# A change to a kernel

A Trainium2 kernel in raw Bass. Each change is traced through the code before it is run; then its result is given, and at the end why.

## The inputs

From the reference program:

~~~python
D_MODEL = 1024
BATCH = 1
SEQ = 1024
DEPTH = 1
GRID_W = 64
CTX_LEN = 256
RET_HEADS = 4
RET_DV = D_MODEL // (2 * RET_HEADS)
RET_DK = RET_DV // 2
HG_HEADS = 4
HG_DV = D_MODEL // (2 * HG_HEADS)
HG_DK = HG_DV
RET_QK_W = RET_HEADS * RET_DK
RET_V_W = RET_HEADS * RET_DV
HG_K_W = HG_HEADS * HG_DK
HG_V_W = HG_HEADS * HG_DV
PROJ_WIDTHS = (RET_QK_W, RET_QK_W, RET_V_W, RET_V_W, HG_K_W, HG_K_W, HG_K_W, HG_V_W, HG_V_W)
PROJ_W = sum(PROJ_WIDTHS)
CHUNK = 64
ROPE_BASE = 10000.0
EPS = 1e-6
N_EXPERTS = 32
TOP_K = 4
D_FF = D_MODEL
SWIGLU_LIMIT = 7.0
SWIGLU_ALPHA = 1.702
MOE_BLOCK = 128
kernel_name = "hybrid_retention_hgrn2_moe_dit"
_drawn_inputs = setup_inputs
def setup_inputs(seed: int = 0) -> dict:
    key = jax.random.key(seed)
    ks = jax.random.split(key, 20)
    f32 = jnp.float32
    sd = D_MODEL ** -0.5
    nrm = lambda k, s: jax.random.normal(k, s, f32)
    return {
        "x": nrm(ks[0], (BATCH, SEQ, D_MODEL)),
        "c": nrm(ks[1], (BATCH, D_MODEL)),
        "ctx": nrm(ks[2], (BATCH, CTX_LEN, D_MODEL)),
        "c_ctx": nrm(ks[3], (D_MODEL,)),
        "w_ada": nrm(ks[4], (DEPTH, D_MODEL, 6 * D_MODEL)) * sd,
        "b_ada": nrm(ks[5], (DEPTH, 6 * D_MODEL)) * 0.02,
        "norm_mix_w": 1.0 + 0.02 * nrm(ks[6], (DEPTH, D_MODEL)),
        "norm_ffn_w": 1.0 + 0.02 * nrm(ks[7], (DEPTH, D_MODEL)),
        "w_in": nrm(ks[8], (DEPTH, D_MODEL, PROJ_W)) * sd,
        "w_out": nrm(ks[9], (DEPTH, D_MODEL, D_MODEL)) * sd,
        "hg_lb": nrm(ks[10], (DEPTH + 1, 2, HG_K_W)) * 0.5,
        "hg_norm_w": 1.0 + 0.02 * nrm(ks[11], (DEPTH, HG_DV)),
        "router_w": nrm(ks[12], (DEPTH, D_MODEL, N_EXPERTS)) * sd,
        "router_b": nrm(ks[13], (DEPTH, N_EXPERTS)) * 0.01,
        "w1": nrm(ks[14], (DEPTH, N_EXPERTS, D_MODEL, 2 * D_FF)) * sd,
        "b1": nrm(ks[15], (DEPTH, N_EXPERTS, 2 * D_FF)) * 0.02,
        "w2": nrm(ks[16], (DEPTH, N_EXPERTS, D_FF, D_MODEL)) * (D_FF ** -0.5),
        "b2": nrm(ks[17], (DEPTH, N_EXPERTS, D_MODEL)) * 0.02,
        "norm_final_w": 1.0 + 0.02 * nrm(ks[18], (D_MODEL,)),
    }
def setup_inputs(seed=0):
    import zlib
    import numpy as np
    out = dict(_drawn_inputs(seed))
    spreads = {}
    factors = {'hg_lb': 2.714,
     'hg_norm_w': 2.982,
     'router_b': 2.855,
     'b1': 6.587,
     'b2': 8.0,
     'norm_final_w': 2.874}
    for name, (base, spread) in spreads.items():
        noise = np.random.default_rng([zlib.crc32(name.encode()), seed]).standard_normal(out[name].shape)
        drawn = base * np.exp(spread * noise) if base else spread * noise
        out[name] = jnp.asarray(drawn.astype(out[name].dtype))
    for name, factor in factors.items():
        out[name] = (out[name] * factor).astype(out[name].dtype)
    return out
~~~

## The kernel

This version passes the check below. Parts that the changes do not touch are left out, as marked.

~~~python
from contextlib import ExitStack
import numpy as np
import concourse.bass as bass
from concourse import mybir
F32 = mybir.dt.float32
F32R = mybir.dt.float32r
U32 = mybir.dt.uint32
I32 = mybir.dt.int32
ALU = mybir.AluOpType
ACT = mybir.ActivationFunctionType
AX = mybir.AxisListType
P = 128
D = 1024
KT = D // P
CTX, SEQ = 256, 1024
CT, LT = CTX // P, SEQ // P
NT = CT + LT
# ... lines 18 to 22 left out
NE = 32
# ... lines 24 to 29 left out
SLOTS = 4
WSLOT = 2048
# ... lines 32 to 34 left out
def constants():
    p = np.arange(P)
    f = np.float32
    out = {"ident": np.eye(P, dtype=f)}
# ... lines 39 to 57 left out
    out["earlier"] = (s < q).astype(f)
# ... lines 59 to 75 left out
    def wait(self, n=None):
# ... lines 77 to 100 left out
def modulate(nc, m, dram, keep):
    with ExitStack() as ctx:
        t = Machine(nc, ctx)
        xt = t.sb("xt", [P, NT, D])
        acc = t.sb("acc", [P, 4 * D])
        rows = t.sb("rows", [48, P])
        cols = t.sb("cols", [P, 48])
        sc = t.sb("sc", [P, 2, KT])
        scs = t.sb("scs", [P, 2, KT])
        square = t.sb("square", [P, D])
        ms = t.sb("ms", [P, NT])
        rstd = t.sb("rstd", [P, NT])
# ... lines 113 to 116 left out
        arow = t.sb("arow", [1, 4 * D])
        tp = [t.ps(f"tp{i}") for i in range(4)]
        pa = t.ps("pa")
        pr = [t.ps(f"pr{i}") for i in range(2)]
        x_in = [t.sem(f"x_in{i}") for i in range(NT)]
        c_in = t.sem("c_in")
        acc_in = t.sem("acc_in")
        zeroed = t.sem("zeroed")
        squared = t.sem("squared")
        ms_ready = t.sem("ms_ready")
        root_ready = t.sem("root_ready")
        normed = t.sem("normed")
        turned = t.sem("turned")
# ... lines 130 to 134 left out
        ada_cols = t.sem("ada_cols")
        dve = t.sem("mod_dve")
        acc_done = t.sem("acc_done")
        row_summed = t.sem("row_summed")
        row_ready = t.sem("row_ready")
        row_out = t.sem("row_out")
        lb_part = t.sem("lb_part")
        slots, landed, released = keep["slots"], keep["landed"], keep["released"]
        uT, lb, oml = keep["uT"], keep["lb"], keep["oml"]
        ident = keep["ident"]
        ctx.callback(t.clear)
        block = ctx.enter_context(nc.Block())
        @block.sync
        def _(sp):
            sp.dma_start(dram["lists"], dram["empty_lists"]).then_inc(keep["emptied"], 16)
            sp.dma_start(dram["sum"][SEQ:, :], dram["spare_rows"]).then_inc(keep["emptied"], 16)
            sp.dma_start(ident[:], dram["ident"]).then_inc(keep["const_in"], 16)
            sp.dma_start(rows[0:16, :], dram["b_ada"][0, 0:2 * D].rearrange("(r p) -> r p", p=P)).then_inc(c_in, 16)
            sp.dma_start(rows[16:24, :], dram["norm_mix_w"][0].rearrange("(r p) -> r p", p=P)).then_inc(c_in, 16)
            sp.dma_start(rows[24:40, :], dram["hg_lb"].rearrange("a b (r p) -> (a b r) p", p=P)).then_inc(c_in, 16)
            sp.dma_start(sc[:, 0, :], dram["c"][0].rearrange("(p k) -> p k", k=KT)).then_inc(c_in, 16)
            sp.dma_start(sc[:, 1, :], dram["c_ctx"].rearrange("(p k) -> p k", k=KT)).then_inc(c_in, 16)
            sp.wait_ge(zeroed, 1)
            sp.dma_start(acc[0:1, :], dram["b_ada"][0:1, 2 * D:]).then_inc(acc_in, 16)
            for i in range(NT):
                src = dram["ctx"][0] if i < CT else dram["x"][0]
                r = i if i < CT else i - CT
                sp.dma_start(xt[:, i, :], src[r * P:(r + 1) * P, :]).then_inc(x_in[i], 16)
            wa = dram["w_ada"][0].rearrange("(p k) n -> p k n", k=KT)
            for n in range(3 * KT):
                g, k = n // KT, n % KT
                if n >= SLOTS:
                    sp.wait_ge(released[n % SLOTS], n // SLOTS)
                sp.dma_start(slots[n % SLOTS][:], wa[:, k, g * WSLOT:(g + 1) * WSLOT]).then_inc(landed[n % SLOTS], 16)
            sp.wait_ge(row_ready, 8)
            sp.dma_start(dram["ada_rows"], arow[:]).then_inc(row_out, 16)
            sp.wait_ge(row_out, 16)
        @block.scalar
        def _(act):
            act.wait_ge(c_in, 80)
            act.activation(scs[:], sc[:], ACT.Sigmoid).then_inc(silu_part, 1)
# ... lines 176 to 178 left out
            for i in range(NT):
                act.wait_ge(x_in[i], 16)
                if i:
                    act.wait_ge(squared, i)
                act.activation(square[:], xt[:, i, :], ACT.Square, accum_out=ms[:, i:i + 1]).then_inc(squared, 1)
            act.wait_ge(ms_ready, 1)
            act.activation(rstd[:], ms[:], ACT.Sqrt).then_inc(root_ready, 1)
            for i in range(NT):
                for b in range(2):
                    n = 2 * i + b
                    act.wait_ge(turned, n + 1)
                    act.activation(uT[:, 4 * b:4 * b + 4, i * P:(i + 1) * P], tp[n % 4][:].rearrange("p (k t) -> p k t", k=4), ACT.Copy).then_inc(evacuated, 1)
        @block.vector
        def _(v):
            c = Steps(v, dve)
            v.memset(acc[:], 0.0).then_inc(zeroed, 1)
            v.memset(ones[:], 1.0).then_inc(zeroed, 1)
            v.wait_ge(silu_part, 1)
            v.tensor_tensor(sc[:], sc[:], scs[:], ALU.mult).then_inc(s_ready, 1)
            v.wait_ge(cols_turned, 1)
            v.tensor_copy(cols[:, 0:40], pa[:, 64:104]).then_inc(cols_ready, 1)
# ... lines 200 to 202 left out
            v.tensor_scalar(oml[:], lb[:], -1.0, 1.0, ALU.mult, ALU.add).then_inc(keep["lb_ready"], 1)
            v.wait_ge(squared, NT)
            v.tensor_scalar(ms[:], ms[:], 1.0 / D, EPS, ALU.mult, ALU.add).then_inc(ms_ready, 1)
            v.wait_ge(root_ready, 1)
            c.link(v.reciprocal(rstd[:], rstd[:]))
            for i in range(NT):
                v.tensor_scalar(xt[:, i, :], xt[:, i, :], rstd[:, i:i + 1], None, ALU.mult).then_inc(normed, 1)
            v.wait_ge(ada_cols, 1)
            pv = pa[:, 0:32].rearrange("p (j b) -> p j b", b=2)
            bias = cols[:, 0:16]
            c.link(v.tensor_tensor(bcol[:], pv[:, 0:8, :], bias[:, 0:8].unsqueeze(2).to_broadcast((P, 8, 2)), ALU.add))
            c.link(v.tensor_tensor(acol[:], pv[:, 8:16, :], bias[:, 8:16].unsqueeze(2).to_broadcast((P, 8, 2)), ALU.add))
            c.link(v.tensor_scalar(acol[:], acol[:], 1.0, None, ALU.add))
            c.link(v.tensor_tensor(acol[:], acol[:], cols[:, 16:24].unsqueeze(2).to_broadcast((P, 8, 2)), ALU.mult))
            v.wait_ge(evacuated, 2 * NT)
            for k in range(KT):
                for b, (a, z) in enumerate([(CTX, N), (0, CTX)]):
                    v.tensor_scalar(uT[:, k, a:z], uT[:, k, a:z], acol[:, k, b:b + 1], bcol[:, k, b:b + 1], ALU.mult, ALU.add).then_inc(keep["u_ready"], 1)
            v.wait_ge(acc_in, 16)
            for n in range(KT, 3 * KT):
                g, k = n // KT - 1, n % KT
                v.wait_ge(landed[n % SLOTS], 16 * (n // SLOTS + 1))
                if k:
                    v.wait_ge(released[(n - 1) % SLOTS], (n - 1) // SLOTS + 1)
                a = acc[:, g * WSLOT:(g + 1) * WSLOT]
                v.scalar_tensor_tensor(a, slots[n % SLOTS][:], sc[:, 0, k:k + 1], a, ALU.mult, ALU.add).then_inc(released[n % SLOTS], 1)
            for j in range(8):
                v.wait_ge(row_summed, j + 1)
                v.tensor_copy(arow[:, j * 512:(j + 1) * 512], pr[j % 2][0:1, :]).then_inc(row_ready, 1)
        @block.tensor
        def _(pe):
            pe.wait_ge(keep["const_in"], 16)
            pe.wait_ge(c_in, 80)
            pe.transpose(pa[:, 64:104], rows[0:40, :], ident[0:40, 0:40]).then_inc(cols_turned, 1)
            pe.wait_ge(s_ready, 1)
            pe.wait_ge(cols_ready, 1)
            for k in range(KT):
                pe.wait_ge(landed[k % SLOTS], 16 * (k // SLOTS + 1))
                for j in range(16):
                    mm = pe.matmul(pa[:, 2 * j:2 * j + 2], slots[k % SLOTS][:, j * P:(j + 1) * P], sc[:, :, k],
                                   start=(k == 0 and j == 0), stop=(k == KT - 1), skip_group_check=True)
                mm.then_inc(released[k % SLOTS], 1)
            pe.matmul(pa[:, 504:505], ident[:], ident[:, 0:1], start=True, stop=True, skip_group_check=True).then_inc(ada_cols, 1)
            for i in range(NT):
                pe.wait_ge(normed, i + 1)
                for b in range(2):
                    n = 2 * i + b
                    if n >= 4:
                        pe.wait_ge(evacuated, n - 3)
                    for k in range(4):
                        tt = pe.transpose(tp[n % 4][:, k * P:(k + 1) * P], xt[:, i, (4 * b + k) * P:(4 * b + k + 1) * P], ident[:])
                    tt.then_inc(turned, 1)
            pe.wait_ge(zeroed, 2)
            for j in range(8):
                n = 3 * KT - 1 if j >= 4 else 2 * KT - 1
                pe.wait_ge(released[n % SLOTS], n // SLOTS + 1)
                if j >= 2:
                    pe.wait_ge(row_ready, j - 1)
                pe.matmul(pr[j % 2][0:1, :], ones[:], acc[:, j * 512:(j + 1) * 512], start=True, stop=True).then_inc(row_summed, 1)
def project(pe, out, uT, tile, w, cols):
    for k in range(KT):
        mm = pe.matmul(out, uT[:, k, tile * P:(tile + 1) * P], w[:, k, cols], start=(k == 0), stop=(k == KT - 1))
    return mm
def retention(nc, m, dram, keep):
    with ExitStack() as ctx:
        t = Machine(nc, ctx)
        vqk = t.sb("r_vqk", [P, NT, 256])
# ... lines 270 to 273 left out
        kd = t.sb("r_kd", [P, NT, P])
# ... lines 275 to 301 left out
        turned, qT_ready, kT_ready, qdT_ready = t.sem("r_turned"), t.sem("r_qT_ready"), t.sem("r_kT_ready"), t.sem("r_qdT_ready")
        s_done, st_ready = t.sem("r_s_done"), t.sem("r_st_ready")
        o_done, squared, ms_ready, root_ready, o_ready, o_out = (t.sem("r_" + x) for x in ("o_done", "squared", "ms_ready", "root_ready", "o_ready", "o_out"))
        slots, landed, released = keep["slots"], keep["landed"], keep["released"]
        uT, ident = keep["uT"], keep["ident"]
        w0 = slots[0][:].rearrange("p (k n) -> p k n", k=KT)
        w1 = slots[1][:].rearrange("p (k n) -> p k n", k=KT)
        base = 3 * KT // SLOTS
        win = dram["w_in"][0].rearrange("(k p) n -> p k n", p=P)
# ... lines 311 to 316 left out
        def _(sp):
            sp.wait_ge(released[0], base)
            sp.wait_ge(released[1], base)
            sp.dma_start(cos[:].rearrange("p a b -> p (a b)"), dram["cos"]).then_inc(trig_in, 16)
            sp.dma_start(sin[:].rearrange("p a b -> p (a b)"), dram["sin"]).then_inc(trig_in, 16)
            with sp.Fori(0, HEADS) as h:
# ... lines 323 to 326 left out
                sp.dma_start(w0[:, :, 0:128], win[:, :, bass.ds(at_v, P)]).then_inc(landed[0], 16)
                sp.dma_start(w0[:, :, 128:192], win[:, :, bass.ds(at_q, RDK)]).then_inc(landed[0], 16)
                sp.dma_start(w0[:, :, 192:256], win[:, :, bass.ds(at_k, RDK)]).then_inc(landed[0], 16)
                sp.wait_ge(g_done, h * 2)
                alone(sp, s_passed)
                sp.dma_start(w1[:, :, 0:128], win[:, :, bass.ds(at_g, P)]).then_inc(landed[1], 16)
# ... lines 333 to 341 left out
        def _(pe):
            pe.wait_ge(keep["u_ready"], 2 * KT)
            with pe.Fori(0, HEADS) as h:
                pe.wait_ge(landed[0], h * 48 + (L0 + 48))
                pe.wait_ge(gate_ready, h * 2)
                for g in range(NT // 2):
                    if g >= 2:
                        pe.wait_ge(vqk_ready, h * 5 + (g - 1))
                    for i in range(2):
                        mm = project(pe, pj[g % 2][:, i * 256:(i + 1) * 256], uT, 2 * g + i, w0, slice(0, 256))
                    mm.then_inc(vqk_done, 1)
                pe.wait_ge(landed[1], h * 16 + (L1 + 16))
                for g in range(2):
                    pe.wait_ge(vqk_ready, h * 5 + (4 + g))
                    for i in range(4):
                        mm = project(pe, pj[(g + 1) % 2][:, i * P:(i + 1) * P], uT, CT + 4 * g + i, w1, slice(0, 128))
                    mm.then_inc(g_done, 1)
                for n in range(4):
# ... lines 360 to 367 left out
                    for i in range(4):
                        tt = pe.transpose(tb[n % 2][:, i * P:(i + 1) * P], src[:, 4 * (n % 2) + i, :], ident[:])
                    tt.then_inc(turned, 1)
                pe.wait_ge(decayed, h + 1)
                pe.wait_ge(o_ready, h * LT)
                for g in range(3):
                    for i in range(4 if g < 2 else 2):
                        mm = pe.matmul(pu[g][:, i * P:(i + 1) * P], kd[:, 4 * g + i, :], vqk[:, 4 * g + i, 0:P], start=True, stop=True)
                    mm.then_inc(u_done, 1)
                pe.wait_ge(dve, h * DVE_STEPS + STATES_AT)
                for g in range(2):
                    pe.wait_ge(qT_ready, h * 2 + (g + 1))
                    pe.wait_ge(kT_ready, h * 2 + (g + 1))
                    for i in range(4):
                        mm = pe.matmul(pu[g][:, i * P:(i + 1) * P], kT[:, 4 * g + i, :], qT[:, 4 * g + i, :], start=True, stop=True)
                    mm.then_inc(s_done, 1)
                for g in range(2):
                    pe.wait_ge(qdT_ready, h * 2 + (g + 1))
                    pe.wait_ge(st_ready, h * 2 + (g + 1))
                    for i in range(4):
                        j = 4 * g + i
                        pe.matmul(po[g][:, i * P:(i + 1) * P], st[:, j, :], vqk[:, CT + j, 0:P], start=True, stop=False)
                        mm = pe.matmul(po[g][:, i * P:(i + 1) * P], qdT[:, j, :], state[:, j, :], start=False, stop=True)
                    mm.then_inc(o_done, 1)
        @block.scalar
        def _(act):
            with act.Fori(0, HEADS) as h:
                act.wait_ge(o_done, h * 2)
                for g in range(NT // 2):
                    act.wait_ge(vqk_done, h * 5 + (g + 1))
                    act.activation(vqk[:, 2 * g:2 * g + 2, :], pj[g % 2][:].rearrange("p (i n) -> p i n", i=2), ACT.Copy).then_inc(vqk_ready, 1)
# ... lines 399 to 401 left out
                for g in range(2):
                    act.wait_ge(turned, h * 4 + (g + 1))
                    act.activation(qT[:, 4 * g:4 * g + 4, :], tb[g][0:RDK, :].rearrange("p (i n) -> p i n", i=4), ACT.Copy).then_inc(qT_ready, 1)
                for g in range(2):
                    act.wait_ge(turned, h * 4 + (g + 3))
                    act.activation(qdT[:, 4 * g:4 * g + 4, :], tb[g][:].rearrange("p (i n) -> p i n", i=4), ACT.Copy).then_inc(qdT_ready, 1)
                for g in range(2):
                    act.wait_ge(o_done, h * 2 + (g + 1))
                    for i in range(4):
                        j = 4 * g + i
                        if j:
                            act.wait_ge(squared, h * LT + j)
                        act.activation(sq[:], po[g][:, i * P:(i + 1) * P], ACT.Square, accum_out=ms[:, j:j + 1]).then_inc(squared, 1)
                act.wait_ge(ms_ready, h + 1)
                act.activation(ms[:], ms[:], ACT.Sqrt).then_inc(root_ready, 1)
        @block.vector
        def _(v):
            v.wait_ge(trig_in, 32)
            with v.Fori(0, HEADS) as h:
                c = Steps(v, dve, h * DVE_STEPS)
                v.wait_ge(vqk_ready, h * 5 + 5)
                a = vqk[:, CT:NT, P:].rearrange("p i (q f d) -> p i q f d", q=2, f=2)
# ... lines 424 to 444 left out
                for g in range(2):
                    v.wait_ge(turned, h * 4 + (g + 1))
                    v.tensor_copy(kT[:, 4 * g:4 * g + 4, :], tb[g][RDK:, :].rearrange("p (i n) -> p i n", i=4)).then_inc(kT_ready, 1)
                v.wait_ge(u_done, h * 3 + 3)
                U = lambda b, i: pu[i // 4][b * RDK:(b + 1) * RDK, (i % 4) * P:(i % 4 + 1) * P]
# ... lines 450 to 463 left out
                v.wait_ge(squared, h * LT + LT)
                v.tensor_scalar(ms[:], ms[:], 1.0 / P, EPS, ALU.mult, ALU.add).then_inc(ms_ready, 1)
                v.wait_ge(root_ready, h + 1)
# ... lines 467 to 471 left out
def hgrn2(nc, m, dram, keep):
    with ExitStack() as ctx:
# ... lines 474 to 488 left out
        val = t.sb("h_val", [P, NT, P])
        gate = t.sb("h_gate", [P, LT, P])
        sigg = t.sb("h_sigg", [P, LT, P])
        ktok = [t.sb(f"h_ktok{d}", [P, NT, P]) for d in range(2)]
        state = [t.sb(f"h_state{d}", [P, LT + 1, P]) for d in range(2)]
        total = t.sb("h_total", [P, 2, NT])
# ... lines 495 to 507 left out
        names = """const_in dve bounds z_done z_sig logf q_done q_sig q_ready v_done v_ready g_done g_sig gate_ready
        cumulated keys_ready pool_sub exped dec_ready turned ktok_ready u_done lev_sub lev_exp lev_ready s_done
         st_ready o_done squared ms_ready root_ready o_ready o_out s_passed""".split()
        S = {x: t.sem("h_" + x) for x in names}
        slots, landed = keep["slots"], keep["landed"]
        uT, ident = keep["uT"], keep["ident"]
        W = [slots[i][:].rearrange("p (k n) -> p k n", k=KT) for i in range(3)]
# ... lines 515 to 517 left out
        RNG = [(0, CTX), (CTX, CTX + 512), (CTX + 512, N)]
# ... lines 519 to 550 left out
        def _(pe):
            with pe.Fori(0, HEADS) as h:
                pe.wait_ge(S["gate_ready"], h * 2)
                pe.wait_ge(landed[0], h * 32 + (L[0] + 32))
                for d in range(2):
                    for j, (a, z) in enumerate(RNG):
# ... lines 557 to 559 left out
                        for k in range(KT):
                            mm = pe.matmul(pj[n % 2][:, 0:z - a], W[0][:, k, d * P:(d + 1) * P], uT[:, k, a:z], start=(k == 0), stop=(k == KT - 1))
                        mm.then_inc(S["z_done"], 1)
                pe.wait_ge(landed[1], h * 32 + (L[1] + 32))
                for j in range(2):
                    pe.wait_ge(S["z_sig"], h * 6 + (5 + j))
                    for k in range(KT):
                        mm = pe.matmul(pj[j][:], W[1][:, k, 0:P], uT[:, k, RNG[j + 1][0]:RNG[j + 1][1]], start=(k == 0), stop=(k == KT - 1))
                    mm.then_inc(S["q_done"], 1)
                for g in range(3):
# ... lines 570 to 573 left out
                    for i in range(min(4, NT - 4 * g)):
                        mm = project(pe, pj[g % 2][:, i * P:(i + 1) * P], uT, 4 * g + i, W[1], slice(P, 2 * P))
                    mm.then_inc(S["v_done"], 1)
                pe.wait_ge(landed[2], h * 16 + (L[2] + 16))
                for g in range(2):
                    pe.wait_ge(S["v_ready"], h * 3 + (g + 2))
                    for i in range(4):
                        mm = project(pe, pj[(g + 1) % 2][:, i * P:(i + 1) * P], uT, CT + 4 * g + i, W[2], slice(0, P))
# ... lines 582 to 593 left out
                for d in range(2):
                    for g in range(3):
# ... lines 596 to 601 left out
                        for i in range(min(4, NT - 4 * g)):
                            c = 4 * g + i
                            mm = pe.matmul(ps[bank][:, i * P:(i + 1) * P], ktok[d][:, c, :], val[:, c, :], start=True, stop=True)
                        mm.then_inc(S["u_done"], 1)
                pe.wait_ge(S["dve"], h * STEPS + STATES_AT)
                def scores(half, i):
# ... lines 608 to 615 left out
                    for l, hl in enumerate(LEVELS[:2]):
# ... lines 617 to 620 left out
                    for r in range(1, NM):
                        mm = pe.matmul(bank[r // 4][:, (r % 4) * P:(r % 4 + 1) * P], wk[:, r + 1, c], wq[:, r + 1, c], start=True, stop=True)
                    mm.then_inc(S["s_done"], 1)
                def output(j):
# ... lines 625 to 629 left out
                    for d in range(2):
                        mm = pe.matmul(out, qdec[d][:, j * P:(j + 1) * P], state[d][:, j, :], start=False, stop=(d == 1))
                    mm.then_inc(S["o_done"], 1)
# ... lines 633 to 639 left out
        def _(act):
            with act.Fori(0, HEADS) as h:
                act.wait_ge(S["bounds"], h + 1)
                act.wait_ge(S["lev_ready"], h * 2)
                for d in range(2):
                    for j, (a, z) in enumerate(RNG):
# ... lines 646 to 655 left out
                for g in range(3):
                    act.wait_ge(S["v_done"], h * 3 + (g + 1))
                    n = min(4, NT - 4 * g)
                    act.activation(val[:, 4 * g:4 * g + n, :], pj[g % 2][:, 0:n * P].rearrange("p (i n) -> p i n", i=n), ACT.Copy).then_inc(S["v_ready"], 1)
# ... lines 660 to 677 left out
                def turned_keys():
                    for n in range(6):
                        d, g = n // 3, n % 3
                        m_ = min(4, NT - 4 * g)
                        act.wait_ge(S["turned"], h * 6 + (n + 1))
                        act.activation(ktok[d][:, 4 * g:4 * g + m_, :], tb[n % 2][:, 0:m_ * P].rearrange("p (i n) -> p i n", i=m_), ACT.Copy).then_inc(S["ktok_ready"], 1)
                def square(half):
                    act.wait_ge(S["o_done"], h * LT + (half + 1) * HT)
                    for j in range(half * HT, half * HT + HT):
                        if j:
                            act.wait_ge(S["squared"], h * LT + j)
                        act.activation(sq[:], po[:, (j % HT) * P:(j % HT + 1) * P], ACT.Square, accum_out=ms[:, j:j + 1]).then_inc(S["squared"], 1)
                    act.wait_ge(S["ms_ready"], h * 2 + (half + 1))
                    act.activation(ms[:, half * HT:(half + 1) * HT], ms[:, half * HT:(half + 1) * HT], ACT.Sqrt).then_inc(S["root_ready"], 1)
# ... lines 692 to 697 left out
        def _(g):
            with g.Fori(0, HEADS) as h:
# ... lines 700 to 702 left out
                g.tensor_tensor(c3(kdec[0]), c3(cum[0])[:, :, P - 1:P].to_broadcast((P, NT, P)), c3(cum[0]), ALU.subtract).then_inc(S["pool_sub"], 1)
# ... lines 704 to 707 left out
                for half in range(2):
                    g.wait_ge(S["s_done"], h * LT + half * HT)
                    for l, hl in enumerate(LEVELS):
# ... lines 711 to 720 left out
        def _(v):
            v.wait_ge(keep["lb_ready"], 2)
            c = Steps(v, S["bounds"])
            for n, (src, sign) in enumerate([(keep["lb"], 1.0), (keep["oml"], 1.0), (keep["oml"], -1.0)]):
                v.tensor_scalar(bound[:, :, :, n], src[:].rearrange("p (d h) -> p h d", d=2), sign, None, ALU.mult).then_inc(keep["bound_part"], 1)
            v.wait_ge(keep["bound_part"], 3)
            v.wait_ge(S["const_in"], 48)
            with v.Fori(0, HEADS) as h:
# ... lines 729 to 748 left out
                for n, (buf, by) in enumerate([(kdec[0], key[0]), (kdec[1], key[1]), (qdec[0], q), (qdec[1], q)]):
                    v.wait_ge(S["exped"], h * 6 + (n + 1))
                    v.tensor_tensor(buf[:], buf[:], by[:], ALU.mult).then_inc(S["dec_ready"], 1)
                def levels(half):
# ... lines 753 to 756 left out
                    for l, hl in enumerate(LEVELS):
# ... lines 758 to 768 left out
                def states():
                    v.wait_ge(S["exped"], h * 6 + 6)
                    v.wait_ge(S["o_done"], h * LT)
                    U = lambda i: ps[i // 4][:, (i % 4) * P:(i % 4 + 1) * P]
# ... lines 773 to 778 left out
                    U = lambda i: ps[(3 + i // 4) % 4][:, (i % 4) * P:(i % 4 + 1) * P]
# ... lines 780 to 792 left out
                def finish(half):
                    sl = slice(half * HT, half * HT + HT)
                    v.wait_ge(S["squared"], h * LT + (half + 1) * HT)
                    v.tensor_scalar(ms[:, sl], ms[:, sl], 1.0 / P, EPS, ALU.mult, ALU.add).then_inc(S["ms_ready"], 1)
                    v.wait_ge(S["root_ready"], h * 2 + (half + 1))
# ... lines 798 to 812 left out
def route(nc, m, dram, keep):
    with ExitStack() as ctx:
# ... lines 815 to 818 left out
        rw = t.sb("o_rw", [P, KT, NE])
        rb = t.sb("o_rb", [P, NE])
        b2 = t.sb("o_b2", [NE, D])
        earlier = t.sb("o_earlier", [P, P])
# ... lines 823 to 833 left out
        vT = t.sb("o_vT", [P, KT, P])
# ... lines 835 to 851 left out
        cnt = t.sb("o_cnt", [NE, 2])
        more = t.sb("o_more", [NE, 3, PARTS])
        units = t.sb("o_units", [NE, 4, UNITS])
        mine = t.sb("o_mine", [NE, PARTS, UNITS])
        iota = t.sb("o_iota", [NE, UNITS + 1 + 2 * PARTS])
# ... lines 857 to 863 stand in the diff
        merged_in, x_in, v_out = ([t.sem(f"o_{n}{j}") for j in range(2)] for n in ("merged_in", "x_in", "v_out"))
        ident = keep["ident"]
# ... lines 866 to 885 stand in the diff
            with sp.Fori(0, LT // 2) as t_:
                at = [sp.snap(t_ * (2 * P) + j * P) for j in range(2)]
                for j in range(2):
                    sp.wait_ge(S["turned"], t_ * 8)
                    alone(sp, S["s_passed"])
                    sp.wait_ge(S["h_ready"], t_ * 2)
# ... lines 892 to 894 left out
                for j in range(2):
                    sp.wait_ge(S["v_ready"], t_ * 2 + (j + 1))
                    alone(sp, S["s_passed"])
                    sp.dma_start(dram["v_rows"][bass.ds(at[j], P), :], vv[j][:]).then_inc(v_out[j], 16)
            for i in range(LT):
                sp.wait_ge(S["out_ready"], i + 1)
                sp.dma_start(dram["sum"][i * P:(i + 1) * P, :], h_[:, i, :]).then_inc(S["sum_out"], 16)
            for j in range(2):
                sp.wait_ge(v_out[j], 8 * LT)
# ... lines 904 to 910 stand in the diff
                    for n in range(2):
                        if j:
                            pe.wait_ge(S["mT_ready"], t_ * 4 + (n + 1))
                        else:
                            pe.wait_ge(S["vT_ready"], t_ * 4)
                        for k in range(4):
                            tt = pe.transpose(tb[n][:, k * P:(k + 1) * P], mt[j][:, (4 * n + k) * P:(4 * n + k + 1) * P], ident[:])
                        tt.then_inc(S["turned"], 1)
                    pe.wait_ge(S["mT_ready"], t_ * 4 + (2 * j + 2))
                    pe.wait_ge(S["h_ready"], t_ * 2)
                    for c in range(4):
                        for k in range(KT):
                            mm = pe.matmul(py[j][:, c // 2, (c % 2) * 256:(c % 2 + 1) * 256], mT[j][:, k, :], W[c][:, k, :], start=(k == 0), stop=(k == KT - 1))
                    mm.then_inc(S["y_done"], 1)
                for j in range(2):
                    pe.wait_ge(S["v_ready"], t_ * 2 + (j + 1))
                    for n in range(2):
                        if j:
                            pe.wait_ge(S["vT_ready"], t_ * 4 + (n + 1))
                        for k in range(4):
                            tt = pe.transpose(tb[n][:, k * P:(k + 1) * P], vv[j][:, (4 * n + k) * P:(4 * n + k + 1) * P], ident[:])
                        tt.then_inc(S["turned"], 1)
                    pe.wait_ge(S["vT_ready"], t_ * 4 + (2 * j + 2))
                    pe.wait_ge(S["lg_ready"], t_ * 2 + j)
# ... lines 935 to 940 stand in the diff
            pe.matmul(pp[:, 0:LT * NE], ones[:], seen[:, 0:LT, :].rearrange("p i e -> p (i e)"), start=False, stop=True).then_inc(S["placed_done"], 1)
            pe.wait_ge(S["dense_ready"], 1)
            for i in range(LT):
                tt = pe.transpose(tb[i // 4][0:NE, (i % 4) * P:(i % 4 + 1) * P], dense[:, i, :], ident[:])
            tt.then_inc(S["denseT_done"], 1)
            pe.wait_ge(S["denseT_ready"], 2)
            for i in range(LT):
                if i >= 2:
                    pe.wait_ge(S["out_ready"], i - 1)
                for n in range(2):
                    mm = pe.matmul(py[i % 2][:, n, :], denseT[:, i, :], b2[:, n * 512:(n + 1) * 512], start=True, stop=True)
                mm.then_inc(S["bias_done"], 1)
            pe.matmul(pl[0:NE, 0:1], seen[:, LT, :], ones[:, 0:1], start=True, stop=True).then_inc(S["counted"], 1)
            pe.wait_ge(S["unit_step"], 1)
            pe.matmul(pl[0:NE, 0:1], earlier[0:NE, 0:NE], n_parts[:], start=True, stop=True).then_inc(S["counted"], 1)
# ... lines 956 to 958 left out
        def _(act):
            with act.Fori(0, LT // 2) as t_:
                def root(j):
                    act.wait_ge(S["h_ready"], t_ * 2 + (j + 1))
                    act.wait_ge(S["squared"], t_ * 2 + j)
                    act.activation(sq[:], h_[:, bass.ds(t_ * 2 + j, 1), :].rearrange("p a n -> p (a n)"), ACT.Square, accum_out=ms[j][:]).then_inc(S["squared"], 1)
                    act.wait_ge(S["ms_ready"], t_ * 2 + (j + 1))
                    act.activation(ms[j][:], ms[j][:], ACT.Sqrt).then_inc(S["root_ready"], 1)
                def turned(j, what, to, ready):
                    for n in range(2):
                        act.wait_ge(S["turned"], t_ * 8 + (4 * what + 2 * j + n + 1))
                        if what:
                            act.wait_ge(S["logits_done"], t_ * 2 + j)
                        act.activation(to[:, 4 * n:4 * n + 4, :], tb[n][:].rearrange("p (k n) -> p k n", k=4), ACT.Copy).then_inc(S[ready], 1)
# ... lines 973 to 980 stand in the diff
            act.wait_ge(S["denseT_done"], 1)
            for n in range(2):
                act.activation(denseT[:, 4 * n:4 * n + 4, :], tb[n][0:NE, :].rearrange("p (i n) -> p i n", i=4), ACT.Copy).then_inc(S["denseT_ready"], 1)
        @block.vector
        def _(v):
            v.memset(ones[:], 1.0).then_inc(S["units_done"], 1)
            v.memset(seen[:, 0, :], 0.0).then_inc(S["seen_ready"], 1)
            v.wait_ge(S["const_in"], 16 * NCONST)
# ... lines 989 to 991 left out
            with v.Fori(0, LT // 2) as t_:
                c = Steps(v, S["dve"], t_ * STEPS + 2)
                for j in range(2):
                    h = h_[:, bass.ds(t_ * 2 + j, 1), :].rearrange("p a n -> p (a n)")
                    v.wait_ge(S["y_done"], t_ * 2 + (j + 1))
                    v.wait_ge(x_in[j], t_ * 16 + 16)
                    c.link(v.tensor_tensor(h, py[j][:].rearrange("p a n -> p (a n)"), g1[:], ALU.mult))
                    v.tensor_tensor(h, h, x[j][:], ALU.add).then_inc(S["h_ready"], 1)
                    v.wait_ge(S["squared"], t_ * 2 + (j + 1))
                    v.tensor_scalar(ms[j][:], ms[j][:], 1.0 / D, EPS, ALU.mult, ALU.add).then_inc(S["ms_ready"], 1)
                    v.wait_ge(S["root_ready"], t_ * 2 + (j + 1))
                    c.link(v.reciprocal(ms[j][:], ms[j][:]))
                    v.wait_ge(v_out[j], t_ * 16)
                    v.wait_ge(S["turned"], t_ * 8)
                    c.link(v.scalar_tensor_tensor(vv[j][:], h, ms[j][:], scale[:], ALU.mult, ALU.mult))
                    v.tensor_tensor(vv[j][:], vv[j][:], shift[:], ALU.add).then_inc(S["v_ready"], 1)
# ... lines 1008 to 1084 left out
def experts(nc, m, dram, keep):
    with ExitStack() as ctx:
        t = Machine(nc, ctx)
        NB = CAP // P
        PIECES, RING = 12, 4
        KH = KT // 2
        more = [t.sb_twice(f"e_slot{i}", [P, WSLOT]) for i in range(SLOTS, PIECES)]
        raw = keep["slots"] + [x[0] for x in more]
        wlo = keep["slots_r"] + [x[1] for x in more]
        whi = [t.sb(f"e_whi{i}", [P, WSLOT], F32R) for i in range(RING)]
# ... lines 1095 to 1111 left out
        names = """const_in set b1_high b1_ready lists_in mid_ready next_ready now_ready pick_ready gates_ready whi_made wlo_dve wlo_pool
        piece_done glu_ready hid_taken sig_made lin_ready act_ready turned hi_made lo_made y_taken scattered
        g_passed a_passed s_passed""".split()
        S = {n: t.sem("e_" + n) for n in names}
        w_in = [t.sem(f"e_w_in{i}") for i in range(PIECES)]
        gath = [t.sem(f"e_gath{i}") for i in range(NB)]
        ident, U, own = keep["ident"], keep["units"], keep["own"]
# ... lines 1119 to 1139 left out
        def _(sp):
            sp.dma_start(g2[:], dram["ada_rows"][:, 3 * D:].to_broadcast((P, D))).then_inc(S["const_in"], 16)
            for i in range(2):
                sp.dma_start(yo[i * NE:(i + 1) * NE].rearrange("p b n -> p (b n)"), dram["b1"][0]).then_inc(S["const_in"], 16)
            def load(i, e):
                w = (dram["w1"] if i < 8 else dram["w2"])[0][bass.ds(e, 1), :, :].rearrange("a (k p) n -> p (a k) n", p=P)[:, i % 2 * KH:(i % 2 + 1) * KH, :]
                to = raw[i][:].rearrange("p (k n) -> p k n", k=KH)
                if i < 8:
                    for f in range(2):
                        col = f * D + i // 2 * 256
                        sp.dma_start(to[:, :, f * 256:(f + 1) * 256], w[:, :, col:col + 256]).then_inc(w_in[i], 16)
                else:
                    col = (i // 2 - 4) * 512
                    sp.dma_start(to, w[:, :, col:col + 512]).then_inc(w_in[i], 32)
# ... lines 1154 to 1163 left out
            for i in range(PIECES):
                sp.wait_ge(w_in[i], n_units * 32 + 32)
                alone(sp, S["s_passed"])
        @block.gpsimd
        def _(g):
# ... lines 1169 to 1183 left out
            with g.Fori(0, n_units) as u:
# ... lines 1185 to 1190 left out
                g.wait_ge(S["turned"], u * GROUPS + FIRST)
# ... lines 1192 to 1218 left out
        def _(pe):
# ... lines 1220 to 1235 left out
            with pe.Fori(0, n_units) as u:
# ... lines 1237 to 1246 left out
                def products(out, hi, lo, nb, i):
                    wait_rest(pe, i, u)
                    wh, wl = whi[i % RING][:], wlo[i][:]
                    for b in range(nb):
                        c = slice(b * P, (b + 1) * P)
                        for k in range(KH):
# ... lines 1253 to 1255 left out
                            mm = pe.matmul(out[:, b, :], lo[:, kk, c], wh[:, w], start=False, stop=(kk == KT - 1))
# ... lines 1257 to 1420 left out
def finish(nc, m, dram, keep):
    with ExitStack() as ctx:
# ... lines 1423 to 1427 left out
        w_in, squared, ms_ready, root_ready, inv_ready, ready, out = (t.sem("f_" + n) for n in ("w_in", "squared", "ms_ready", "root_ready", "inv_ready", "ready", "out"))
# ... lines 1429 to 1465 left out
def build(nc, dram, stages=99):
    with ExitStack() as ctx:
# ... lines 1468 to 1473 left out
        slots = [m.sb_twice(f"slot{i}", [P, WSLOT]) for i in range(SLOTS)]
        keep = dict(
            slots=[x[0] for x in slots], slots_r=[x[1] for x in slots],
            landed=[m.sem(f"landed{i}") for i in range(SLOTS)], released=[m.sem(f"released{i}") for i in range(SLOTS)],
            ident=m.sb("ident", [P, P]), const_in=m.sem("const_in"),
# ... lines 1479 to 1498 left out
    arrays, dram = {}, {}
# ... lines 1500 to 1508 left out
~~~

## The check

Each version is built for the chip and then run in the instruction-level simulator with its race detector on. The run must end, and the outputs must be finite and agree with the reference within bounds. A version can fail by a data race, a semaphore race, a deadlock, NaN or inf, wrong values, a read of memory that it has not written, or a refusal by the build. The simulator fills memory that was never written with NaN and refuses most reads of bytes that still belong to an earlier tile. The race detector takes semaphore waits and drains, with what follows from them, as order. Queue order serves between TensorE's matmuls and transposes, except in the row-tile case below; on another engine it does not order a compute instruction's write after an earlier compute instruction's read, whatever the distance. It also counts as data races, when nothing orders them, two engines on one PSUM bank and 32-partition quadrant, reads included; two matmuls from different row tiles of one tiling mode into one bank and quadrant; and two Pool instructions in which different Q7 cores both read or both write the same 16 partitions, the cores being counted from each operand's start partition. A wait on an engine's compute instruction covers its earlier compute instructions. Most reads of SBUF or PSUM bytes last written under another tensor's name are refused, padding included.

## Change 1, to the kernel above

~~~diff
--- before.py
+++ after.py
@@ -857,7 +857,7 @@
         tb = [t.ps(f"o_tb{i}") for i in range(2)]
         py = [t.ps(f"o_py{j}", [P, 2, 512]) for j in range(2)]
         pl, pp = t.ps("o_pl"), t.ps("o_pp")
-        names = """const_in dve turned mT_ready y_done h_ready squared ms_ready root_ready v_ready
+        names = """w_in const_in dve turned mT_ready y_done h_ready squared ms_ready root_ready v_ready
         vT_ready logits_done lg_ready top_ready exped sel_ready placed_done dense_ready denseT_done denseT_ready bias_done out_ready
         sum_out dest_ready scattered seen_ready counted unit_step units_done v_passed s_passed""".split()
         S = {n: t.sem("o_" + n) for n in names}
@@ -866,20 +866,20 @@
         W = [keep["slots"][i][:].rearrange("p (k n) -> p k n", k=KT) for i in range(4)]
         ctx.callback(t.clear)
         block = ctx.enter_context(nc.Block())
-        NCONST = 16
+        NCONST = 9
         STEPS = 2 * 3
         @block.sync
         def _(sp):
             wo = dram["w_out"][0].rearrange("(k p) n -> p k n", p=P)
             for j in range(4):
-                sp.dma_start(W[j], wo[:, :, j * 256:(j + 1) * 256]).then_inc(S["const_in"], 16)
+                sp.dma_start(W[j], wo[:, :, j * 256:(j + 1) * 256]).then_inc(S["w_in"], 16)
+            sp.dma_start(rw[:], dram["router_w"][0].rearrange("(k p) e -> p k e", p=P)).then_inc(S["w_in"], 16)
             for n, dst in enumerate((g1, shift, scale, g2)):
                 sp.dma_start(dst[:], dram["ada_rows"][:, n * D:(n + 1) * D].to_broadcast((P, D))).then_inc(S["const_in"], 16)
             sp.dma_start(fw[:], dram["norm_ffn_w"].to_broadcast((P, D))).then_inc(S["const_in"], 16)
-            sp.dma_start(rw[:], dram["router_w"][0].rearrange("(k p) e -> p k e", p=P)).then_inc(S["const_in"], 16)
             sp.dma_start(rb[:], dram["router_b"].to_broadcast((P, NE))).then_inc(S["const_in"], 16)
-            sp.dma_start(b2[:], dram["b2"][0]).then_inc(S["const_in"], 16)
-            sp.dma_start(earlier[:], dram["earlier"]).then_inc(S["const_in"], 16)
+            sp.dma_start(b2[:], dram["b2"][0]).then_inc(S["w_in"], 16)
+            sp.dma_start(earlier[:], dram["earlier"]).then_inc(S["w_in"], 16)
             sp.dma_start(tokens[:], dram["tokens"]).then_inc(S["const_in"], 16)
             sp.dma_start(experts[:], dram["experts"]).then_inc(S["const_in"], 16)
             sp.dma_start(iota[:], dram["unit_ids"]).then_inc(S["const_in"], 16)
@@ -904,7 +904,7 @@
             sp.wait_ge(S["sum_out"], 16 * LT)
         @block.tensor
         def _(pe):
-            pe.wait_ge(S["const_in"], 16 * NCONST)
+            pe.wait_ge(S["w_in"], 16 * 5)
             with pe.Fori(0, LT // 2) as t_:
                 for j in range(2):
                     pe.wait_ge(merged_in[j], t_ * 16 + 16)
@@ -935,6 +935,7 @@
                     for k in range(KT):
                         mm = pe.matmul(pl[:, 0:NE], vT[:, k, :], rw[:, k, :], start=(k == 0), stop=(k == KT - 1))
                     mm.then_inc(S["logits_done"], 1)
+            pe.wait_ge(S["w_in"], 16 * 7)
             pe.wait_ge(S["sel_ready"], 1)
             pe.wait_ge(S["seen_ready"], 1 + LT)
             pe.matmul(pp[:, 0:LT * NE], earlier[:], sel[:].rearrange("p i e -> p (i e)"), start=True, stop=False)
@@ -973,8 +974,8 @@
                 turned(0, 0, mT[0], "mT_ready")
                 turned(1, 0, mT[1], "mT_ready")
                 root(0)
+                turned(0, 1, vT, "vT_ready")
                 root(1)
-                turned(0, 1, vT, "vT_ready")
                 turned(1, 1, vT, "vT_ready")
             act.wait_ge(S["top_ready"], 1)
             act.activation(ex[:], ex[:], ACT.Exp).then_inc(S["exped"], 1)
~~~

### Trace

1. The diff, hunk by hunk.
- Names: one new semaphore, `o_w_in`, in `S`.
- `NCONST` goes from 16 to 9. It feeds the vector engine's `v.wait_ge(S["const_in"], 16 * NCONST)`.
- Sync: the four `W[j]` loads (`keep["slots"]` 0 to 3), `rw`, `b2` and `earlier` now increment `w_in`. The `rw` load moves up to stand after the `W` loads.
- Tensor, at the head: the wait on `const_in` for 16 * NCONST becomes `w_in` for 16 * 5 = 80.
- Tensor, after the loop: a new wait on `w_in` for 16 * 7 = 112.
- Scalar: `turned(0, 1, vT, "vT_ready")` moves ahead of `root(1)`.

2. Does 9 match what is left on `const_in`? The old count was W 4, ada rows 4, `fw`, `rw`, `rb`, `b2`, `earlier`, `tokens`, `experts`, `iota`: 4 + 4 + 8 = 16. Seven move away (4 + `rw` + `b2` + `earlier`). Left are `g1, shift, scale, g2`, `fw`, `rb`, `tokens`, `experts`, `iota` = 9, reaching 144. The vector wait asks for 16 * 9 = 144, which is the whole total. No hang and no early pass. The `w_in` total is 7 * 16 = 112, so neither tensor wait asks for more than arrives.

3. Does the scalar reorder close a cycle? First trip, t_ = 0.
- Scalar: `turned(0,0)` and `turned(1,0)` wait for `turned` 1 to 4, then `root(0)` waits for `h_ready` 1, and gives `squared` 1 and, after `ms_ready` 1, `root_ready` 1.
- Vector, j = 0: after `root_ready` 1 it makes `v_ready` 1. Its `v_out` and `turned` waits are for t_ * 16 = 0 and t_ * 8 = 0.
- Tensor: `y_done` 1 and 2 need `mT_ready` 2 and 4, both given before `root(0)`. Then `v_ready` 1 lets through the j = 0 transposes, giving `turned` 5 and 6.
- Scalar: `turned(0,1)` waits for `4*1 + 0 + n + 1` = 5 and 6 and for `logits_done` >= 0, and gives `vT_ready` 1 and 2.
- Scalar: `root(1)` waits for `h_ready` 2 and `squared` 1. Vector j = 1 gives `h_ready` 2 from `y_done` 2, without needing `vT_ready`.
- `v_ready` 2 follows, then `turned` 7 and 8 and `turned(1,1)` with `logits_done` 1.
No printed wait in this chain points back to `root(1)` before `turned(0,1)`.

4. Could the vector engine need logits between j = 0 and j = 1? Lines 1008 to 1084 are left out. In the old order `root(1)` came before `vT_ready` 1, so logits could not exist until the vector engine had reached j = 1's `h_ready`. A vector wait for logits placed between them would have hung the earlier version. In the last trip, t_ = 3, the values are shifted by 24 for `turned` and 6 for `h_ready`, with the same shape. The `vT` overwrite in `turned(1,1)` still waits for `logits_done` t_ * 2 + 1. The `sq` overwrite in `root(1)` still waits for `squared` t_ * 2 + 1. The reorder closes clean.

5. Is the tensor engine still covered for what it reads after the loop? `earlier[:]` and `b2` are first read after `pe.wait_ge(S["w_in"], 16 * 7)`, which is the full total of `w_in`, so all seven have landed. `ones` is memset on the vector engine before the `seen[:, 0, :]` memset that gives `seen_ready`. The wait for `seen_ready` 1 + LT covers it. `ident` is not among these loads. This part closes.

6. Does `pe.wait_ge(S["w_in"], 16 * 5)` mean that W[0..3] and `rw` have landed? The issue order on sync is W0, W1, W2, W3, `rw`, then the five loads on `const_in`, then `rb`, then `b2` and `earlier` on `w_in`. Sync has no wait among them: the printed lines from `wo = ...` to the `iota` load are all plain `dma_start` calls. So seven transfers that increment `w_in` can be in flight together.

7. How the count forms. The Trainium skill's DMA page says that each participating engine posts its own +1, that completion is not FIFO per issuing engine, and that two DMAs in flight sharing one semaphore let a later one's early engine completions fill the count. Here `w_in` can read 80 from, for example, W0 to W3 giving 64, with `rw` giving 12 of its 16 and `b2` giving 4. `b2` is [32, 1024] and `earlier` is [128, 128], while each W piece is [128, 8, 256], 1 MiB, so the later small loads can finish on some engines while a W load is unfinished on another. Up to 32 increments from `b2` and `earlier` are able to stand in for two whole earlier loads.

8. Could something order `b2` and `earlier` after the wait? That would need sync to wait for something that the tensor engine signals after its wait of 80. Their issue follows the `rb` load directly, and the tensor engine's first increment comes only after its wait. Nothing holds them back. The earlier version did not have this form: it waited for all 16 loads on `const_in`, where only the full total satisfies the wait. The other shared counts also fit that rule, such as `c_in` 80 from exactly five loads.

9. What follows behind the loose wait. The first `pe.matmul(py[j]...)` reads `W[c]`, and the logits matmul reads `rw[:, k, :]`. With the 80 made up partly by `b2` or `earlier`, a piece of W or `rw` may not have landed when that wait passes. The wait itself is the first thing met.

10. Remaining places. Vector-side reads of `g1`, `scale`, `shift`, `rb` and the rest sit behind the 144 wait. Whether a left-out gpsimd or vector line reads `b2` or `earlier` is not shown. In the printed lines only the tensor engine reads them. The clear of `o_w_in` is registered with `t.clear` like the others, and the tensor engine's 112 wait consumes the full total before the block ends.

11. Weighing. The reorder and both totals hold. The fault is the partial wait: 80 of 112 on a semaphore whose seven increments are all unordered. It holds on every schedule as a structural matter, since different sets of increments can meet the wait. The forecast is a semaphore race reported at the tensor engine's head wait on `w_in`, with a data race on the weights as the second candidate.

Verdict before the run: it fails with a semaphore race (chance of passing: 5 in 100).

### Result

The version failed with a semaphore race.

~~~text
SemaphoreRace: PE (I-2690) waits for semaphore $201 o_w_in >= 80, which can be met by SP (I-2606) (incremented it to 16), SP (I-2607) (incremented it to 32), SP (I-2608) (incremented it to 48), SP (I-2609) (incremented it to 64), SP (I-2610) (incremented it to 80) and also by SP (I-2608) (incremented it to 48), SP (I-2609) (incremented it to 64), SP (I-2610) (incremented it to 80), SP (I-2617) (incremented it to 96), SP (I-2618) (incremented it to 112): on hardware the wait may pass after either.
~~~

## Trying a fix

Steps 6 to 8 found it: I-2617 and I-2618, the `b2` and `earlier` loads, can complete the 80 on `o_w_in` instead of I-2606 and I-2607, W[0] and W[1]. Both need a semaphore of their own, so that 80 becomes a full total while the tensor head wait stays short.

~~~diff
--- before.py
+++ after.py
@@ -858,5 +858,5 @@
         py = [t.ps(f"o_py{j}", [P, 2, 512]) for j in range(2)]
         pl, pp = t.ps("o_pl"), t.ps("o_pp")
-        names = """w_in const_in dve turned mT_ready y_done h_ready squared ms_ready root_ready v_ready
+        names = """w_in late_in const_in dve turned mT_ready y_done h_ready squared ms_ready root_ready v_ready
         vT_ready logits_done lg_ready top_ready exped sel_ready placed_done dense_ready denseT_done denseT_ready bias_done out_ready
         sum_out dest_ready scattered seen_ready counted unit_step units_done v_passed s_passed""".split()
@@ -879,6 +879,6 @@
             sp.dma_start(fw[:], dram["norm_ffn_w"].to_broadcast((P, D))).then_inc(S["const_in"], 16)
             sp.dma_start(rb[:], dram["router_b"].to_broadcast((P, NE))).then_inc(S["const_in"], 16)
-            sp.dma_start(b2[:], dram["b2"][0]).then_inc(S["w_in"], 16)
-            sp.dma_start(earlier[:], dram["earlier"]).then_inc(S["w_in"], 16)
+            sp.dma_start(b2[:], dram["b2"][0]).then_inc(S["late_in"], 16)
+            sp.dma_start(earlier[:], dram["earlier"]).then_inc(S["late_in"], 16)
             sp.dma_start(tokens[:], dram["tokens"]).then_inc(S["const_in"], 16)
             sp.dma_start(experts[:], dram["experts"]).then_inc(S["const_in"], 16)
@@ -936,5 +936,5 @@
                         mm = pe.matmul(pl[:, 0:NE], vT[:, k, :], rw[:, k, :], start=(k == 0), stop=(k == KT - 1))
                     mm.then_inc(S["logits_done"], 1)
-            pe.wait_ge(S["w_in"], 16 * 7)
+            pe.wait_ge(S["late_in"], 16 * 2)
             pe.wait_ge(S["sel_ready"], 1)
             pe.wait_ge(S["seen_ready"], 1 + LT)
~~~

`w_in` now receives only the four W loads and `rw`, so 80 is its whole total; the two late loads give 32, all of which the wait after the loop asks for. `const_in` keeps its nine. One more semaphore is taken: with `o_w_in` at $201 and about thirty names after it, 256 likely leaves room. What remains is a left-out reader that leaned on the old wait for all constants, or a fault in the scalar reorder that the race hid. Chance of passing: 88 in 100.

The patched version passed the check.

The run confirms that 80 on `w_in` and 32 on `late_in` are full totals, and that no second fault lay behind the race in the simulator; the patched version was not run on a chip. The patch cures the fault at the cost of one more semaphore and keeps the short head wait, the nine loads on `const_in` and the scalar reorder. The feared left-out reader, a guess in the forecast, did not show. The printed code shows no other place to mend.

## Why change 1 failed

The deciding rule, from the message and the Trainium skill's DMA page, is that completion is not FIFO per issuing engine, so a partial count on a semaphore shared by transfers that are in flight together does not say which transfers landed. Before the change, the wait for all 16 loads on `const_in` protected these reads.

The same page reports stale data read after such a shared count.

The trace in hindsight. The forecast of the trace was right. Steps 6 to 8 decided it, and they hold. Step 7's example fills the last 4 increments from `b2` in place of part of `rw`, while the message counts whole transfers and leaves out two `W` loads; both readings show the same fault.

Step 4 reasons about left-out vector lines. The patched version keeps `turned(0, 1, vT, "vT_ready")` before `root(1)` and `NCONST = 9`, and it passed, so the run bears out steps 2 to 4 in the simulator, though it tested neither hunk alone. The data race that step 11 names as second candidate was not reported there.

To carry over. When a change splits a shared DMA semaphore or moves its waits, count every transfer that can be in flight on each semaphore. A wait for less than their total names no particular transfer, so loads that are needed later want their own semaphore, or must be issued only after the wait has passed or after the loads that it counts have landed.
